# A change to a kernel

A Trainium2 kernel in Tile. Each change is traced through the code before it is run; then its result is given, and at the end why.

## The inputs

From the reference program:

~~~python
D_MODEL = 1024
BATCH = 1
SEQ = 256
DEPTH = 2
MIX_WIDTH = D_MODEL
M_HEADS = 4
M_HEAD_DIM = (MIX_WIDTH // 2) // M_HEADS
M_WIDTH = M_HEADS * M_HEAD_DIM
A_HEADS = 8
A_HEAD_DIM = (MIX_WIDTH - M_WIDTH) // A_HEADS
A_WIDTH = A_HEADS * A_HEAD_DIM
D_FF = 4 * D_MODEL
CONV_WIDTH = 5
M_CHUNK = 64
DILATED_PATTERNS = ((128, 1), (512, 4), (2048, 16))
BAND_BLOCK = 64
ROPE_THETA = 10000.0
NORM_EPS = 1e-6
NEG_INF = -1e30
IN_SPLITS = (M_WIDTH, M_WIDTH, M_WIDTH, M_WIDTH, 2 * M_HEADS, 2 * M_HEADS, A_WIDTH, A_WIDTH, A_WIDTH)
IN_WIDTH = 4 * M_WIDTH + 4 * M_HEADS + 3 * A_WIDTH
N_MIXERS = 2
POOL_WINDOWS = (2, 4, 8, 16)
POOL_GROUPS = len(POOL_WINDOWS)
POOL_GROUP_DIM = D_MODEL // POOL_GROUPS
N_HEADS = 16
N_KV_GROUPS = 4
HEADS_PER_GROUP = N_HEADS // N_KV_GROUPS
HEAD_DIM = D_MODEL // N_HEADS
Q_DIM = N_HEADS * HEAD_DIM
KV_DIM = N_KV_GROUPS * HEAD_DIM
N_BRANCHES = 3
IN_PROJ_DIM = Q_DIM + 2 * N_BRANCHES * KV_DIM + N_BRANCHES * N_HEADS
CMP_STRIDE = 16
def setup_inputs(seed=0):
    out = dict(first_inputs(seed))
    for name, value in second_inputs(seed + 1).items():
        if name != "x":
            out[name + "_2"] = value
    return out
def setup_inputs(seed=0):
    import zlib
    import numpy as np
    out = dict(_drawn_inputs(seed))
    spreads = {}
    factors = {'gate_i_b': 8.0,
     'head_norm_g': 3.848,
     'nsa_pe_k_2': 8.0,
     'nsa_w1_k_2': 3.085,
     'nsa_w2_k_2': 3.171,
     'nsa_pe_v_2': 3.909}
    for name, (base, spread) in spreads.items():
        noise = np.random.default_rng([zlib.crc32(name.encode()), seed]).standard_normal(out[name].shape)
        drawn = base * np.exp(spread * noise) if base else spread * noise
        out[name] = __import__('jax').numpy.asarray(drawn.astype(out[name].dtype))
    for name, factor in factors.items():
        out[name] = (out[name] * factor).astype(out[name].dtype)
    return out
~~~

## The kernel

This version passes the check below. Parts that the changes do not touch are left out, as marked.

~~~python
import math
from contextlib import ExitStack
import numpy as np
import concourse.bass as bass
import concourse.tile as tile
from concourse import mybir
from concourse.bass import ds
F32 = mybir.dt.float32
F32R = mybir.dt.float32r
BF16 = mybir.dt.bfloat16
I32 = mybir.dt.int32
AF = mybir.ActivationFunctionType
# ... lines 13 to 15 left out
KT = D // 128
# ... lines 17 to 41 left out
def _consts():
# ... lines 43 to 64 left out
    for g, w in enumerate(POOL_W):
# ... lines 66 to 101 left out
def wload(K, src, kt, n, cut=1):
# ... lines 103 to 109 left out
    K.line = [last] if K.line else []
    return v
def wsplit(K, v, kt, n, perm=None, cut=1):
# ... lines 113 to 116 left out
    for d, (h, l) in [(v[:, q], (hi[:, q], lo[:, q])) for q in part] if perm is None else [
# ... lines 118 to 120 left out
        with behind(K, list(K.hold) + K.hold_at.pop(K.loads - 1, [])):
            nc.scalar.activation(h, d, AF.Copy)
            K.lo.tensor_tensor(l, d, h.bitcast(F32), op=OP.subtract)
    return hi, lo
def behind(K, hold=None):
# ... lines 126 to 135 left out
class W:
    def __init__(self, K, src, kt, n, perm=None, per=None, cut=1):
# ... lines 138 to 140 left out
        for k0 in range(0, kt, per):
            q = min(per, kt - k0)
            self.parts.append(wsplit(K, wload(K, src[:, k0:k0 + q, :], q, n, cut), q, n, perm, cut))
# ... lines 144 to 146 left out
class Packed:
    def __init__(self, ap, per, k0=0, k1=None, n=slice(None)):
        self.ap, self.per, self.k0, self.n = ap, per, k0, n
    def __getitem__(self, at):
        _, k, n = at
        n = self.n if n == slice(None) else n
        b, o = divmod(self.k0 + k.start, self.per)
        q = k.stop - k.start
        if o + q > self.per:
            return Packed(self.ap, self.per, self.k0 + k.start, None, n)
# ... lines 157 to 160 left out
    nc.tensor.matmul(ps, l[0], r[0], start=start, stop=False)
    nc.tensor.matmul(ps, l[0], r[1], start=False, stop=False)
    nc.tensor.matmul(ps, l[1], r[0], start=False, stop=stop)
def bank(K, tag):
    return K.ps.tile([128, 512], F32, name=tag, tag=tag, bufs=K.banks[tag])
def any_bank(K):
    K.flip = not K.flip
    return bank(K, "mm" if K.flip else "mx")
def evac_hl(K, dst_hi, dst_lo, ps):
    return (K.nc.scalar.activation(dst_hi, ps, AF.Copy),
            K.nc.vector.tensor_tensor(dst_lo, ps, dst_hi.bitcast(F32), op=OP.subtract))
def transpose_hl(K, xT, src, t, nk, k0=0):
    for q in range(0, nk, 4):
        n = min(4, nk - q)
        ps = any_bank(K).rearrange("p (a b) -> p a b", a=4)
        for j in range(n):
            K.nc.tensor.transpose(ps[:, j, :], src[:, (q + j) * 128:(q + j + 1) * 128], K.ident)
        last = evac_hl(K, xT[:, k0 + q:k0 + q + n, 0, t * 128:(t + 1) * 128],
                       xT[:, k0 + q:k0 + q + n, 1, t * 128:(t + 1) * 128], ps[:, :n, :])
# ... lines 180 to 183 left out
def row_bc(K, pool, src, n, name=None, tag=None, tile=None):
# ... lines 185 to 188 left out
def rms_factor(K, x, fill=None):
# ... lines 190 to 195 left out
        K.last = [nc.scalar.activation(junk, x[:, h * 512:(h + 1) * 512], AF.Square, accum_out=ss[:, h:h + 1])]
# ... lines 197 to 205 left out
def layer_norm(K, pool, x, g, b, out, fill=None, done=None, hold=()):
# ... lines 207 to 209 left out
    with K.tc.high_priority():
# ... lines 211 to 219 left out
        for h in range(2):
            o = slice(h * 512, (h + 1) * 512)
            last = nc.vector.scalar_tensor_tensor(out[:, o], out[:, o], mv[:, 3:4], b[:, o], op0=OP.mult, op1=OP.add)
            if done is not None:
                done(h)
    return last
def out_rows(K, wo, yT, k0, nk, x, scale=None, ws=None, tiles=(0, 1)):
    ws = ws or [W(K, wo[:, q:q + 2, :], 2, 1024) for q in range(k0, k0 + nk, 2)]
    for t in tiles:
        for h in range(2):
            ps = bank(K, "mm")
            for n, w in enumerate(ws):
                gemm_tm(K, ps, w, h * 512, 512, yT, t, nk=2, k0=k0 + 2 * n, first=n == 0, last=n == len(ws) - 1)
# ... lines 233 to 252 left out
def gemm_cm(K, ps, w, c0, m, xT, nk=KT):
    for k in range(nk):
        mm3(K.nc, ps, w(k, c0, c0 + m), chan(xT, k), k == 0, k == nk - 1)
def gemm_tm(K, ps, w, c0, n, xT, t, nk=KT, k0=0, first=True, last=True):
    for k in range(nk):
        mm3(K.nc, ps, tok(xT, k0 + k, t), w(k, c0, c0 + n), first and k == 0, last and k == nk - 1)
# ... lines 259 to 261 left out
        K.nc.vector.scalar_tensor_tensor(o, o, scale, acc[t][h], op0=OP.mult, op1=OP.add)
# ... lines 263 to 265 left out
def down_chunk(K, acc, w, hT, nk, first, last, tiles=(0, 1)):
# ... lines 267 to 269 left out
def rope_cm(K, pool, ps, cos, sin, perm, out, name="rp", scale=1.0, tag="mm"):
    nc = K.nc
    n = ps.shape[1]
    if tag is None:
        sw = pool.tile([128, n], F32, name=name + "r", tag=name + "r", bufs=2)
        for q in range(4):
            nc.scalar.activation(sw[32 * q:32 * q + 32], ps[32 * (q ^ 1):32 * (q ^ 1) + 32], AF.Copy, scale=scale)
        nc.vector.scalar_tensor_tensor(out, ps, scale, cos, op0=OP.mult, op1=OP.mult)
# ... lines 278 to 281 left out
    nc.scalar.activation(raw, ps, AF.Copy, scale=scale)
# ... lines 283 to 293 left out
def dilated_half(K, pool, cst, qT, kT, v, yT, hq):
# ... lines 295 to 299 left out
    for hh in range(4):
        h = hq * 4 + hh
        pb = 64 * (h % 2)
        ps = bank(K, "acc")
# ... lines 304 to 316 left out
        else:
            nc.scalar.activation(pT, pt, AF.Copy)
# ... lines 319 to 327 left out
def rows_T(K, yT, src, nk, k0, tiles=(0, 1)):
    ps = bank(K, "mx")[:, :nk * 256].rearrange("p (k i) -> p k i", k=nk)
# ... lines 330 to 333 left out
    evac_hl(K, yT[:, k0:k0 + nk, 0, c], yT[:, k0:k0 + nk, 1, c], ps[:, :, c])
def conv_silu(K, pool, ps, taps, out):
    nc = K.nc
    y = pool.tile([128, 256], F32, name="cy", tag="rpr", bufs=2)
    nc.scalar.activation(out, ps, AF.Copy)
    nc.scalar.activation(y, out, AF.Copy, scale=taps(2))
# ... lines 340 to 347 left out
def gate_rows(K, pool, cst, gT, S):
    nc = K.nc
    ps = bank(K, "acc").rearrange("p (a b) -> p a b", a=2)
# ... lines 351 to 358 left out
    R = lambda q: gm if q == M else (ga if q < 4 else gb)[:36, q % 4, :]
    nc.gpsimd.memset(R(FC), 0.0)
    nc.gpsimd.memset(gm, 0.0)
    nc.vector.tensor_copy(R(LI), ps[:36, 0, :])
    nc.vector.tensor_copy(R(TMP2), ps[:36, 1, :])
    nc.scalar.activation(R(TMP), R(TMP2), AF.Abs)
    nc.scalar.activation(R(TMP), R(TMP), AF.Exp, scale=-1.0)
    nc.scalar.activation(R(TMP), R(TMP), AF.Ln, bias=1.0)
    nc.vector.tensor_scalar(R(LF), R(TMP2), 0.0, None, op0=OP.min)
    nc.vector.tensor_tensor(R(LF), R(LF), R(TMP), op=OP.subtract)
    for d in range(2):
        s = slice(32 * d, 32 * d + 4)
        v = (lambda a: a[s]) if d == 0 else (lambda a: a[s][:, ::-1])
        nc.vector.tensor_tensor_scan(v(R(FC)), v(one), v(R(LF)), 0.0, op0=OP.mult, op1=OP.add)
    nc.vector.tensor_tensor(R(G), R(LI), R(FC), op=OP.subtract)
    for d in range(2):
        s = slice(32 * d, 32 * d + 4)
        v = (lambda a: a[s]) if d == 0 else (lambda a: a[s][:, ::-1])
        nc.vector.tensor_tensor_scan(v(R(M)), v(one), v(R(G)), -BIG, op0=OP.mult, op1=OP.max)
    nc.vector.tensor_tensor(R(TMP), R(FC), R(M), op=OP.add)
    nc.scalar.activation(R(EN), R(TMP), AF.Exp, scale=-1.0)
    nc.vector.tensor_scalar(R(EN), R(EN), math.sqrt(128.0), None, op0=OP.mult)
    nc.vector.tensor_scalar(gm, gm, -1.0, None, op0=OP.mult)
    pt = bank(K, "acc")[:, :144].rearrange("p (q t c) -> p q t c", q=2, t=2)
    for q, src in enumerate((G, EN)):
        for t in range(2):
            nc.tensor.transpose(pt[:, q, t, :], R(src)[:, t * 128:(t + 1) * 128], K.ident[:36, :36])
    col = pool.tile([128, 2, 2, 36], F32, name="gcol", bufs=1)
    nc.vector.tensor_copy(col, pt)
    S.col, S.M = col, R(M)
def mlstm_head(K, pool, cst, qT, kT, v1, gs, S, yT, h):
# ... lines 390 to 415 left out
    for t in range(2):
# ... lines 417 to 429 left out
        nc.scalar.activation(o, po[:, 0, 0:128], AF.Copy, scale=dn[:, 0:1])
# ... lines 431 to 441 left out
def hybrid_layer(K, x, L, A, cst, prm, n2g, gbias, rs, wv, late, pool2, ahead):
    nc = K.nc
    w_in = rows_kt(A["w_in"][L])
    with ExitStack() as es:
# ... lines 446 to 452 left out
        def proj_tm(c, each):
            w = W(K, w_in[:, :, c:c + 512], KT, 512)
            for t in range(2):
                ps = bank(K, "mm")
# ... lines 457 to 459 left out
        for t in range(2):
            rms_scale(K, x[:, t, :], rs[t], g1, xn[:, t, :])
            K.hold = transpose_hl(K, xT, xn[:, t, :], t, KT)
            ps = bank(K, "mm")
            gemm_tm(K, ps, wv, 0, 512, xT, t)
            nc.scalar.activation(v1[:, t, :, 0:128], ps.rearrange("p (h d) -> p h d", h=4), AF.Copy)
# ... lines 466 to 468 left out
        ps = bank(K, "mm")[:16, :256]
        gemm_cm(K, ps, wg, 0, 16, xT)
        gT = pool.tile([16, 256], F32, name="gT")
        nc.scalar.activation(gT, ps, AF.Identity, bias=gbias[:, L:L + 1])
        S = Ctx()
        gate_rows(K, pool, cst, gT, S)
        K.hold = []
# ... lines 476 to 482 left out
        def mlstm_qk(n):
            w = W(K, w_in[:, :, n * 512:(n + 1) * 512], KT, 512) if n else wq
            for b in range(4):
                ps = bank(K, "mm")[:, :256]
# ... lines 487 to 494 left out
        def attn_qk(n, hq):
            c = (2064, 2576)[n] + hq * 256
            w = W(K, w_in[:, :, c:c + 256], KT, 256)
            for b in range(2):
                ps = bank(K, "mm")[:, :256]
                gemm_cm(K, ps, w, b * 128, 128, xT)
                rope_cm(K, pool, ps, cst("cos"), cst("sin"), cst("perm"), qk[n][:, hq * 2 + b, :],
                        scale=-0.125 if n == 0 else 1.0, tag=None if n else "mm")
# ... lines 503 to 509 left out
        proj_tm(3088, lambda t, ps: nc.scalar.activation(av[:, t, :], ps, AF.Copy))
# ... lines 511 to 524 left out
    for q in range(4):
        ps = bank(K, "acc").rearrange("p (k i) -> p k i", k=2)
# ... lines 527 to 530 left out
        for j in range(2):
            k = 2 * q + j
            g = n2g[:, L * 8 + k:L * 8 + k + 1]
            K.hold = [nc.scalar.activation(xT[:, k, 0, :], ps[:, j, :], AF.Copy, scale=g),
# ... lines 535 to 545 left out
        K.hold = K.hold if f == 0 else []
# ... lines 547 to 566 left out
    ahead = ahead(pool)
# ... lines 568 to 573 left out
    return rs, ahead
def pool_ahead(K, A, pool):
    nc = K.nc
    P = Ctx()
# ... lines 578 to 582 left out
    P.w = wsplit(K, raw, KT, 256)
    P.fg = row_bc(K, pool, A["final_g"], D, "fg")
    pc = pool.tile([128, C2.shape[1]], F32, name="poolc")
    nc.sync.dma_start(pc, A["c2"])
    P.amat = pc.rearrange("p (s g t) -> p s g t", s=2, g=4)
    P.g = row_bc(K, pool, A["ln_g_2"][0, 0], D, "lng")
    P.b = row_bc(K, pool, A["ln_b_2"][0, 0], D, "lnb")
    return P
def pool_mix(K, x, rs, P, pool):
    nc = K.nc
    (hi, lo), fg, amat, g, b = P.w, P.fg, P.amat, P.g, P.b
# ... lines 594 to 598 left out
    ps = [any_bank(K).rearrange("p (q t) -> p q t", q=2) for _ in range(4)]
# ... lines 600 to 604 left out
    K.hold = []
# ... lines 606 to 627 left out
        K.lo = nc.gpsimd
        for c, K.hold in zip((0, FF2), hold):
            w.append(W(K, wg[:, :, c:c + 256], KT, 256))
        K.lo = nc.vector
# ... lines 632 to 675 left out
        K.hold = []
# ... lines 677 to 682 left out
def causal_group(K, pool, diag, q, k, v, po, tiles):
# ... lines 684 to 686 left out
    for i in range(4):
        ps = pt = bank(K, "acc")
# ... lines 689 to 700 left out
        else:
            nc.scalar.activation(pT[:, c0:c1], pt[:, c0:c1], AF.Copy)
# ... lines 703 to 707 left out
def gated(K, pool, yg, po, r, first, tiles=(0, 1)):
# ... lines 709 to 711 left out
        K.nc.vector.tensor_tensor(yg, po, bc(r, 64), op=OP.mult)
        return
    tmp = pool.tile([128, 2, 4, 64], F32, name="ntmp", bufs=2)[:, s]
    K.nc.vector.tensor_tensor(tmp, po, bc(r, 64), op=OP.mult)
    K.nc.vector.tensor_tensor(yg, yg, tmp, op=OP.add)
def compressed_pair(K, pool, cst, qT, gp, kcb, vcb, gcol, yg, first):
    nc = K.nc
    ps = bank(K, "acc").rearrange("p (t a i n) -> p t a i n", t=2, a=2, i=4)
# ... lines 720 to 740 left out
    nc.scalar.activation(pcT, pt, AF.Copy)
# ... lines 742 to 748 left out
def nsa_layer(K, x, A, route):
    nc = K.nc
    with ExitStack() as es:
# ... lines 752 to 764 left out
        hold, K.hold = K.hold, []
# ... lines 766 to 768 left out
        def value(n, t):
            ps = bank(K, "mm")[:, :256]
            gemm_tm(K, ps, wkv[n], 256, 256, xT, t)
            nc.scalar.activation(vv[n][:, t].rearrange("p g d -> p (g d)"), ps, AF.Copy)
# ... lines 773 to 779 left out
        def keys(n):
            for b in range(2):
                ps = bank(K, "mm")[:, :256]
                gemm_cm(K, ps, wkv[n], b * 128, 128, xT)
                rope_cm(K, pool, ps, cos, sin, perm, kT[n][:, b, :], tag="mx")
        def gates():
            w = W(K, w_in[:, :, 2560:2608], KT, 48)
            ps = bank(K, "mm")[:48, :256]
# ... lines 788 to 794 left out
        def queries(gp):
            w = W(K, w_in[:, :, gp * 512:(gp + 1) * 512], KT, 512,
                  perm=lambda o: o.rearrange("p (i a d) -> p a i d", a=2, d=64))
            for i in range(4):
                ps = bank(K, "mm")[:, :256]
# ... lines 800 to 802 left out
        def hidden(n):
# ... lines 804 to 808 left out
            for q in range(2):
                ps = bank(K, "mm")[:, :256]
                gemm_cm(K, ps, w, n * 256 + q * 128, 128, xT)
                nc.scalar.activation(rb[:, q, :], ps, AF.Copy)
            blk = pool.tile([128, 16, 4, 15], F32, name="blk", bufs=1)
            for g in range(4):
                pd = bank(K, "mm")[:, :256]
# ... lines 816 to 824 left out
            ph = bank(K, "mm")[:, :60]
# ... lines 826 to 835 left out
        def compressed():
# ... lines 837 to 841 left out
            pk = bank(K, "mm")[:, :60]
# ... lines 843 to 849 left out
            for g in range(4):
                pv = bank(K, "mm")[:15, :64]
# ... lines 852 to 854 left out
        def causal(g, yg, first, tiles=(0, 1), branches=(0, 1)):
# ... lines 856 to 873 left out
        K.hold = []
# ... lines 875 to 896 left out
        S = Route(K, A) if route else None
# ... lines 898 to 904 left out
        self.tile, self.at = tile, 0
# ... lines 906 to 913 left out
class Route:
    def __init__(self, K, A):
        nc = K.nc
        self.K, self.off, n = K, {}, C4.shape[1]
# ... lines 918 to 921 left out
        K.line = [nc.sync.dma_start(self.w, A["router"])]
        self.cst = lambda q: ct[:O4[q][1], O4[q][0]:O4[q][0] + O4[q][2]]
        onsu = K.xp.tile([128, 256], F32R, name="onsu", tag="junk")
        self.on, self.su = onsu[:, :128], onsu[:, 128:]
        nc.scalar.activation(self.on, self.cst("su"), AF.Identity, scale=0.0, bias=1.0)
        nc.scalar.activation(self.su, self.cst("su"), AF.Copy)
# ... lines 928 to 930 left out
    def choose(self, x, t):
        K, nc, sc, w, xT, lg, rk, Q = self.K, self.K.nc, self.sc, self.w, self.xT, self.lg, self.rk, self.Q
        for q in range(2):
# ... lines 934 to 938 left out
            nc.scalar.activation(o, ps, AF.Copy)
        ps = bank(K, "acc")[:, :8]
# ... lines 941 to 959 left out
        K, nc, Q, m = self.K, self.K.nc, self.Q, self.msk
# ... lines 961 to 971 left out
def route_order(K, pool, S):
# ... lines 973 to 1003 left out
    R = wide(pool, 48, 192 + 64, name="R").rearrange("p (a b) -> p a b", a=6)
    for q in range(6):
        nc.vector.tensor_tensor(gt, ge, Q[:, q:q + 1, :].to_broadcast([128, 8, 8]), op=OP.mult)
        nc.vector.tensor_reduce(R[:, q, :], gt, axis=AX.X, op=OP.add)
    ri = pool.tile([1, 17], I32, name="ri")
    nc.vector.tensor_copy(ri[:, 0:16], R[0:1, 0:2, :].rearrange("p a b -> p (a b)"))
    ov = sc(9)[0:1]
    nc.vector.tensor_tensor(ov[:, 0:8], R[0:1, 1, :], cst("lim")[0:1, :], op=OP.is_gt)
    nc.vector.tensor_reduce(ov[:, 8:9], ov[:, 0:8], axis=AX.X, op=OP.max)
    nc.vector.tensor_copy(ri[:, 16:17], ov[:, 8:9])
    cw = pool.tile([128, 8, 2, 2], F32R, name="cw")
    for t in range(2):
        nc.vector.tensor_copy(cw[:, :, t, 0], R[:, 4 + t, :])
        nc.vector.tensor_tensor(cw[:, :, t, 1], R[:, 4 + t, :], cw[:, :, t, 0].bitcast(F32), op=OP.subtract)
    return R, ri, cw
class Tile:
    def __init__(self, s0, kind):
# ... lines 1021 to 1023 left out
        self.xg, self.P, self.sb, self.sg, self.hT = None, None, False, {}, {}
    def take(self, o):
        self.xg, self.PT, self.cs = o.xg, o.PT, o.cs
def buffer(K, pool, name, i, shape, dt, bufs):
    b = K.boxes.get(name)
    return b[i % len(b)] if b else pool.tile(shape, dt, name=name, bufs=bufs)
def select(K, pool, R, p, tl, tiles=(0, 1)):
    nc = K.nc
    if tl.P is None:
        tl.P = pool.tile([128, 2, 128], F32, name="P", bufs=2)
        tl.Pr = pool.tile([128, 2, 128], F32R, name="Pr", bufs=2)
    m = tl.m
    src = K.iota[:, None, :m].to_broadcast([128, 128 // m, m])
    for t in tiles:
        K.last = nc.vector.tensor_scalar(tl.P[:, t, :].rearrange("p (a b) -> p a b", b=m), src, float(tl.s0),
                                R[:, 2 + t, p:p + 1], op0=OP.add, op1=OP.is_equal)
    if 1 in tiles:
        K.last = nc.vector.tensor_copy(tl.Pr, tl.P)
def gather(K, pool, x, R, cw, p, tl, n):
    gather_x(K, pool, x, R, p, tl, n)
    gather_w(K, pool, cw, p, tl, n)
def gather_x(K, pool, x, R, p, tl, n, between=None):
# ... lines 1046 to 1049 left out
    xg = buffer(K, pool, f"xg{n}", 0, *([[128, KT, m], F32] if tl.full else [[128, KT, m // 64, 128], F32R]), dbl)
    if between is None:
        if tl.P is None:
            select(K, pool, R, p, tl)
        steps = [(k, t) for k in range(KT) for t in range(2)]
    else:
        select(K, pool, R, p, tl, [0])
        K.hold_at[K.loads + 2] = [K.last]
        steps = [(k, t) for t in range(2) for k in range(KT)]
    ps = {}
    hold = []
    for k, t in steps:
        if between is not None and (k, t) == (4, 0):
            hold = [between()]
            select(K, pool, R, p, tl, [1])
        if t == 0 and k % 4 == 0:
            ps[k] = bank(K, "mm")[:, :4 * m].rearrange("p (a b) -> p a b", a=4)
        k0 = k - k % 4
        with behind(K, hold):
            nc.tensor.matmul(ps[k0][:, k % 4, :], x[:, t, k * 128:(k + 1) * 128], tl.P[:, t, :m],
# ... lines 1070 to 1073 left out
        if tl.full:
            nc.scalar.activation(xg[:, k0:k0 + 4, :], ps[k0], AF.Copy)
        elif half:
            evac_hl(K, xg[:, k0:k0 + 4, 0, 0:64], xg[:, k0:k0 + 4, 0, 64:128], ps[k0])
        else:
            evac_hl(K, xg[:, k0:k0 + 4, 0, :], xg[:, k0:k0 + 4, 1, :], ps[k0])
    tl.xg = xg
def gather_w(K, pool, cw, p, tl, n):
    nc = K.nc
    dbl = 2 if n == 0 else 1
    Pr = tl.Pr
    pp = bank(K, "mm")
    for t in range(2):
        nc.tensor.matmul(pp[:, t * 128:(t + 1) * 128], Pr[:, t, :], K.identr, start=True, stop=True)
    for t in range(2):
        nc.tensor.matmul(pp[:, 256:258], Pr[:, t, :], cw[:, p, t, :], start=t == 0, stop=t == 1)
    tl.PT = pool.tile([128, 256], F32R, name=f"PT{n}", bufs=dbl)
    K.flip8 = (K.flip8 + 1) % 8
    tl.cs = K.cs[:, K.flip8:K.flip8 + 1]
    nc.scalar.activation(tl.PT, pp[:, 0:256], AF.Copy)
    nc.vector.tensor_reduce(tl.cs, pp[:, 256:258], axis=AX.X, op=OP.add)
# ... lines 1095 to 1103 left out
def fold(K, pool, a, ps, m=64):
    K.nc.scalar.activation(a, ps[64:128, :], AF.Copy)
    K.nc.vector.tensor_tensor(a, ps[0:64, :], a, op=OP.add)
    if m == 32:
        b = pool.tile([32, 512], F32, name="fq")
        K.nc.scalar.activation(b, a[32:64], AF.Copy)
# ... lines 1110 to 1113 left out
        self.p, self.tiles = p, [Tile(*t) for t in tiles]
        self.static = 0 if p == 0 else None
        self.full = self.tiles[0].full
def run_experts(K, pool, A, x, R, ri, cw, y, experts, hook=None, last=False):
    nc = K.nc
    NF = FE // 512
    def begin(E):
# ... lines 1121 to 1126 left out
        E.gu = [Packed(gu[c], 4) for c in range(2 * NF)]
        E.dn = Packed(A["moe_dn"][ds(e, 1)].rearrange("o b p (k n) -> (o b) p k n", k=2), 2)
        for n, tl in enumerate(E.tiles):
            tl.n, tl.g = (f"l{E.p}", "l") if tl.full else (n, n)
        enter(E, 0)
    def enter(E, n):
        if E.tiles[n].xg is None:
            gather(K, pool, x, R, cw, E.p, E.tiles[n], E.tiles[n].n)
    def up1(E, f):
        w = (Raw if E.full else W)(K, E.gu[f], KT, 512)
        for tl in E.tiles:
            ps = bank(K, "mm")
            for k in range(KT):
                if tl.full:
                    G = 128 // tl.m
                    prod_full(K, tl, ps, k % G, tl.xg[:, k], w(k, 0, 512), k < G, k >= KT - G)
                else:
                    prod(K, tl, ps, tl.xg[:, k], w(k, 0, 512), k == 0, k == KT - 1)
# ... lines 1145 to 1147 left out
    def up2(E, f):
        w = (Raw if E.full else W)(K, E.gu[NF + f], KT, 512)
        for tl in E.tiles:
            ps = bank(K, "mm")
            for k in range(KT):
                if tl.full:
                    G = 128 // tl.m
                    prod_full(K, tl, ps, k % G, tl.xg[:, k], w(k, 0, 512), k < G, k >= KT - G)
                else:
                    prod(K, tl, ps, tl.xg[:, k], w(k, 0, 512), k == 0, k == KT - 1)
# ... lines 1158 to 1160 left out
    def mid(E, f):
        for tl in E.tiles:
# ... lines 1163 to 1166 left out
            pt = bank(K, "mm")[:, :4 * m].rearrange("p (a b) -> p a b", a=4)
# ... lines 1168 to 1176 left out
    def down(E, f):
        w = (Raw if E.full else W)(K, E.dn[:, f * 4:f * 4 + 4, :], 4, 1024)
        for tl in E.tiles:
# ... lines 1180 to 1191 left out
            if tl.sb:
                if f == 0:
                    a = buffer(K, pool, "sacc", 0, [128, D], F32, 1)
                    tl.acc = [a[:, 0:512], a[:, 512:1024]]
                for h in range(2):
                    ps = bank(K, "mm")
# ... lines 1198 to 1211 left out
        tl, = E.tiles
# ... lines 1213 to 1217 left out
            combine(tl, [h])
    def weigh(tl, halves=(0, 1)):
        if K.weighed is not None and K.weighed[0] is not tl:
            K.weighed[1]()
        K.weighed = tl, lambda: combine(tl, halves)
        a, b = K.ye
        for h in halves:
            o = slice(h * 512, (h + 1) * 512)
            nc.scalar.activation(a[:, o], tl.acc[h], AF.Copy, scale=tl.cs)
            nc.vector.scalar_tensor_tensor(b[:, o], tl.acc[h], tl.cs, a[:, o].bitcast(F32),
                                           op0=OP.mult, op1=OP.subtract)
        tl.y = a, b
    def combine(tl, halves=(0, 1)):
        if K.weighed is None or K.weighed[0] is not tl:
            return
        K.weighed = None
        a, b = tl.y
        for t in range(2):
            for h in halves:
                o = slice(h * 512, (h + 1) * 512)
                ps = bank(K, "mm")
                nc.tensor.matmul(ps, tl.PT[:, t * 128:(t + 1) * 128], a[:, o], start=True, stop=False)
                nc.tensor.matmul(ps, tl.PT[:, t * 128:(t + 1) * 128], b[:, o], start=False, stop=True)
                nc.vector.tensor_tensor(y[:, t, o], ps, y[:, t, o], op=OP.add)
    def settle():
        if late:
            combine(late.pop(0))
        if late:
            weigh(late[0])
    steps = [(E, f) for E in experts for f in range(NF)]
    late, begun = [], set()
    N = len(steps)
    for i in range(N + 2):
        for E, f in steps[i:i + 3]:
            if id(E) not in begun:
                begun.add(id(E))
                begin(E)
        if i < N:
            E, f = steps[i]
            if f == 0:
                for n in range(1, len(E.tiles)):
                    enter(E, n)
            up1(E, f)
            yield E, f
        if hook is not None:
            hook(i)
        if 1 <= i <= N:
            mid(*steps[i - 1])
        settle()
        if i < N:
            up2(E, f)
            yield E, f
        if i >= 2:
            E, f = steps[i - 2]
            if last and i == N + 1:
                finish(E, f)
                break
            down(E, f)
            if f == NF - 1:
                while late:
                    settle()
                late = list(E.tiles)
                weigh(late[0])
            yield E, f
    while late:
        settle()
def moe_layer(K, x, A, out, ps1, S):
    nc = K.nc
    with ExitStack() as es:
        pool = es.enter_context(K.tc.tile_pool(name="moe", reuse_waits="tile", bufs=1))
        K.cs, K.flip8 = pool.tile([128, 8], F32, name="cs"), 0
        K.identr = pool.tile([128, 128], F32R, name="identr")
        K.iota = pool.tile([128, 128], F32, name="iota")
        F0, F1 = (0, "f"), (128, "f")
        H = lambda s0: (s0, "h")
        NF = FE // 512
        with K.tc.tile_pool(name="exp", reuse_waits="tile", bufs=1) as ep:
            ps1.close()
            K.ps = es.enter_context(K.tc.tile_pool(name="psx", reuse_waits="tile", bufs=1,
                                                   space=bass.MemoryType.PSUM))
# ... lines 1298 to 1304 stand in the diff
            E = [Expert(p, t) for p, t in enumerate(([F0], [F0, H(128)], [F0], [F0], [F0], [(0, "s")], [(0, "q")], [(0, "q")]))]
            gather_x(K, ep, x, S.Q, 0, E[0].tiles[0], 0, lambda: S.place(1))
            K.hold_at[K.loads + 3] = [K.last]
            R, ri, cw = route_order(K, pool, S)
            nc.vector.tensor_copy(K.identr, K.ident)
            gather_w(K, ep, cw, 0, E[0].tiles[0], 0)
            y = K.xTp.tile([128, 2, D], F32, name="y", tag="xT0")
            ye = K.xTp.tile([128, 2, D], F32R, name="ye", tag="xT1")
            K.ye, K.weighed = (ye[:, 0], ye[:, 1]), None
            for t in range(2):
# ... lines 1315 to 1330 stand in the diff
                    p, n = ahead[i - 3]
# ... lines 1332 to 1341 stand in the diff
                    done += 1
            for _ in light:
                pass
            over = nc.values_load(ri[0:1, 16:17], min_val=0, max_val=1)
            with K.tc.If(over > 0):
                K.line = []
                rest = ((0, F1), (1, H(192)), (2, F1), (3, H(128)), (5, H(64)), (6, H(32)), (7, H(32)))
                for _ in go([Expert(p, [t]) for p, t in rest]):
                    pass
        with K.tc.tile_pool(name="fin", reuse_waits="tile", bufs=1) as fp:
            g = row_bc(K, fp, A["ln_g_2"][1, 1], D, "lng")
            b = row_bc(K, fp, A["ln_b_2"][1, 1], D, "lnb")
            o = fp.tile([128, 2, D], F32, name="o")
            hold = []
            for t in range(2):
                def store(h):
                    c = slice(h * 512, (h + 1) * 512)
                    nc.sync.dma_start(out[0, t * 128:(t + 1) * 128, c], o[:, t, c])
                hold = [layer_norm(K, fp, y[:, t, :], g, b, o[:, t, :], None, store, hold)]
def build(tc, A, out, stage=None):
    nc = tc.nc
    K = Ctx()
    K.lo = nc.vector
    K.tc, K.nc, K.hold, K.hold_at, K.spare, K.loads, K.line, K.boxes = tc, nc, [], {}, {}, 0, [], {}
    with ExitStack() as es:
        K.cons = es.enter_context(tc.tile_pool(name="cons", reuse_waits="tile", bufs=1))
        K.xp = es.enter_context(tc.tile_pool(name="xp", reuse_waits="tile", bufs=1))
        K.raw = es.enter_context(tc.tile_pool(name="raw", reuse_waits="tile", bufs=5))
        K.hl = es.enter_context(tc.tile_pool(name="hl", reuse_waits="tile", bufs=4))
        dense = es.enter_context(ExitStack())
        K.xTp = dense.enter_context(tc.tile_pool(name="xT", reuse_waits="tile", bufs=1))
        K.banks, K.flip = {"mm": 2, "mx": 2, "acc": 4}, False
        K.ident = K.cons.tile([128, 128], F32, name="ident")
        nc.scalar.dma_start(K.ident, A["ident"])
        half = K.cons.tile([128, 4], F32, name="mhalf")
        K.mhalf = half[:, 0:1]
        nc.vector.memset(K.mhalf, -0.5)
        nc.scalar.activation(half[:, 1:2], K.mhalf, AF.Square)
        ps1 = es.enter_context(ExitStack())
        K.ps = ps1.enter_context(tc.tile_pool(name="ps", reuse_waits="tile", bufs=4, space=bass.MemoryType.PSUM))
        x = K.xp.tile([128, 2, D], F32, name="x", tag="x")
        for t in range(2):
            with tc.high_priority():
                nc.sync.dma_start(x[:, t, :], A["x"][0, t * 128:(t + 1) * 128, :])
        if stage in (None, "hyb", "pool"):
            rs = [rms_factor(K, x[:, t, :]) for t in range(2)]
        with ExitStack() as ms:
            mlp = lambda: ms.enter_context(tc.tile_pool(name="mlp", reuse_waits="tile", bufs=1))
            if stage in (None, "hyb"):
                cp = ms.enter_context(tc.tile_pool(name="c1", reuse_waits="tile", bufs=1))
                ct = cp.tile([128, C1.shape[1]], F32, name="c1")
                cst = lambda n: (sel if n in O0 else ct)[:(O0 | O1)[n][1], (O0 | O1)[n][0]:(O0 | O1)[n][0] + (O0 | O1)[n][2]]
                prm = K.cons.tile([128, 80], F32, name="prm")
                sel = K.cons.tile([128, 72], F32, name="sel")
                n2g = K.cons.tile([128, 16], F32, name="n2g")
                gb = half[:16, 2:4]
                def consts():
                    nc.sync.dma_start(gb, A["gate_b"])
                    nc.sync.dma_start(prm, A["conv"])
                    nc.sync.dma_start(sel, A["c0"])
                    nc.sync.dma_start(ct, A["c1"])
                    nc.sync.dma_start(n2g, A["n2g"])
                    nc.vector.tensor_scalar(prm, prm, 0.5, None, op0=OP.mult)
                with ExitStack() as m0:
                    rs, wv = hybrid_layer(K, x, 0, A, cst, prm, n2g, gb, rs, None, consts,
                                          lambda: m0.enter_context(tc.tile_pool(name="mlp0", reuse_waits="tile", bufs=1)),
                                          lambda pool: first_weights(K, A, 1) if stage is None else None)
                if stage is None:
                    pools = []
                    mlp1 = lambda: pools.append(mlp()) or pools[0]
                    rs, ahead = hybrid_layer(K, x, 1, A, cst, prm, n2g, gb, rs, wv, lambda: None, mlp1,
                                             lambda pool: pool_ahead(K, A, pool))
                    scaled = pool_mix(K, x, rs, ahead, pools[0])
            elif stage == "pool":
                pool = mlp()
                scaled = pool_mix(K, x, rs, pool_ahead(K, A, pool), pool)
        if stage in (None, "pool"):
            ffn_layer(K, x, A, scaled)
        S = None
        if stage in (None, "nsa"):
            x, S = nsa_layer(K, x, A, stage is None)
        if stage in (None, "moe"):
            if S is None:
                S = Route(K, A)
# ... lines 1426 to 1448 left out
def kernel(**inputs):
# ... lines 1450 to 1453 left out
    for name, a in arrays_of(inputs).items():
# ... lines 1455 to 1461 left out
~~~

## The check

Each version is built for the chip and then run in the instruction-level simulator with its race detector on. The run must end, and the outputs must be finite and agree with the reference within bounds. A version can fail by a data race, a semaphore race, a deadlock, NaN or inf, wrong values, a read of memory that it has not written, or a refusal by the build. The simulator fills memory that was never written with NaN and refuses most reads of bytes that still belong to an earlier tile. Tile gives a tile its slot at its first write; tiles of one tag take their slots in the order in which the code first writes them, while other ready work may be reordered; a deadlock over slots is found when the kernel is built. The race detector takes semaphore waits and drains, with what follows from them, as order. Queue order serves between TensorE's matmuls and transposes, except in the row-tile case below; on another engine it does not order a compute instruction's write after an earlier compute instruction's read, whatever the distance. It also counts as data races, when nothing orders them, two engines on one PSUM bank and 32-partition quadrant, reads included; two matmuls from different row tiles of one tiling mode into one bank and quadrant; and two Pool instructions in which different Q7 cores both read or both write the same 16 partitions, the cores being counted from each operand's start partition. A wait on an engine's compute instruction covers its earlier compute instructions. Most reads of SBUF or PSUM bytes last written under another tensor's name are refused, padding included.

## Change 1, to the kernel above

~~~diff
--- before.py
+++ after.py
@@ -1298,7 +1298,7 @@
             K.banks = {"mm": 4, "acc": 4}
             spare = [("xg0", 2), ("more", 1), ("box0", 1), ("box1", 1), ("box2", 1)]
             for q in range(44):
-                for n in range(q > 0, 5 if q < 2 else 2):
+                for n in range(q > 0, (5, 4)[q] if q < 2 else 2):
                     K.spare[K.loads + 7 + 9 * q + n] = lambda n=n: ep.tile(
                         [128, 2048], F32, name=f"spare{n}", tag=spare[n][0], bufs=spare[n][1])
             nc.vector.tensor_copy(K.iota, S.cst("iota"))
@@ -1315,16 +1315,35 @@
                 nc.vector.tensor_scalar(y[:, t, :], x[:, t, :], ALPHA, None, op0=OP.mult)
             go = lambda *a: run_experts(K, ep, A, x, R, ri, cw, y, *a)
             E[1].tiles[1].sb = True
-            ahead = [(1, 0), (1, 1), (5, 0), (6, 0), (7, 0)]
+            ahead = [(1, 0), (1, 1)]
+            slots = {6: 0, 7: 32, 5: 64}
+            def few():
+                b = ep.tile([128, 2048], F32, name="box2", tag="box2")
+                xg = b[:, 0:1024].rearrange("p (k m) -> p k m", m=128)
+                K.boxes["sgl"] = [b[:, c:c + 512] for c in (1024, 1536)]
+                P = b[:, 1536:1792].rearrange("p (t m) -> p t m", t=2)
+                for p, c in slots.items():
+                    tl = E[p].tiles[0]
+                    select(K, ep, R, p, tl)
+                    for t in range(2):
+                        nc.vector.tensor_copy(P[:, t, c:c + tl.m], tl.P[:, t, :tl.m])
+                    gather_w(K, ep, cw, p, tl, f"l{p}")
+                    tl.xg = xg[:, :, c:c + tl.m]
+                for k0 in range(0, KT, 4):
+                    ps = bank(K, "mm").rearrange("p (a b) -> p a b", a=4)
+                    for k in range(k0, k0 + 4):
+                        for t in range(2):
+                            nc.tensor.matmul(ps[:, k % 4, :], x[:, t, k * 128:(k + 1) * 128], P[:, t, :],
+                                             start=t == 0, stop=t == 1)
+                    nc.scalar.activation(xg[:, k0:k0 + 4, :], ps, AF.Copy)
             def boxes():
-                b = [ep.tile([128, 2048], t, name=f"box{n}", tag=f"box{n}") for n, t in enumerate((F32R, F32, F32))]
-                g = [b[1][:, c:c + 512] for c in range(0, 2048, 512)]
+                b = [ep.tile([128, 2048], t, name=f"box{n}", tag=f"box{n}") for n, t in enumerate((F32R, F32))]
                 K.boxes["xg1"] = [b[0][:, 0:1024].rearrange("p (k o m) -> p k o m", o=1, m=128)]
                 K.boxes["hT1"] = [b[0][:, c:c + 512].rearrange("p (k o m) -> p k o m", o=1, m=128) for c in (1024, 1536)]
-                K.boxes["sg1"], K.boxes["sgl"], K.boxes["sacc"] = g[0:2], g[2:4], [b[2][:, 0:1024]]
-                for p, c, m in ((5, 1024, 64), (6, 1536, 32), (7, 1792, 32)):
-                    K.boxes[f"xgl{p}"] = [b[2][:, c:c + KT * m].rearrange("p (k m) -> p k m", m=m)]
+                K.boxes["sg1"], K.boxes["sacc"] = [b[1][:, c:c + 512] for c in (0, 512)], [b[1][:, 1024:2048]]
             def hook(i):
+                if i == 2:
+                    few()
                 if i == 4:
                     boxes()
                 if 3 <= i < len(ahead) + 3:
@@ -1332,10 +1351,10 @@
                     select(K, ep, R, p, E[p].tiles[n])
                 if 4 <= i < len(ahead) + 4:
                     p, n = ahead[i - 4]
-                    gather(K, ep, x, R, cw, p, E[p].tiles[n], f"l{p}" if p > 1 else n)
-            light, done, due = go([E[5], E[6], E[7]]), 0, 0.0
-            rate = (0.4, 1.35, 0.45, 0.45, 0.45)
-            for q, (e, f) in enumerate(go([E[q] for q in (0, 1, 2, 3, 4)], hook, True)):
+                    gather(K, ep, x, R, cw, p, E[p].tiles[n], n)
+            light, done, due = go([E[6], E[7], E[5]]), 0, 0.0
+            rate = (0.4, 1.4, 0.48, 0.48, 0.48)
+            for e, f in go([E[q] for q in (0, 1, 2, 3, 4)], hook, True):
                 if E[5].tiles[0].xg is not None:
                     due += rate[e.p]
                 while done < int(due) and next(light, None):
~~~

### Trace

1. The hunks, in order.
 - Spare loop: the upper bound goes from 5 to 4 for `q == 1`. The key `K.loads + 20` (tag `box2`) disappears; the `q == 0` keys stay.
 - `ahead` keeps only (1,0) and (1,1). `slots` gives columns 0 to 31 (p=6), 32 to 63 (p=7), 64 to 127 (p=5).
 - New `few()`: takes tag `box2` (bufs 1), with xg at 0:1024, `sgl` at 1024 and 1536, and P at 1536:1792. It uses `mm` banks and tags P, Pr, PTl5 to PTl7.
 - `boxes()`: box0 and box1 only; `sacc` moves to box1 1024:2048.
 - `hook`: `few()` at i == 2; boxes at i == 4 as before.
 - `gather` of the ahead list uses plain `n`; the light order becomes 6, 7, 5; the rates change.

2. Column layout in `few`. The old diff lines give m = 64 for p=5 and 32 for p=6 and p=7. P is filled at 0:32, 32:64 and 64:128, so all 128 columns for both t are written before the matmuls read them. Each product writes `ps[:, k % 4, :]`, 128 fp32, four to a bank, and each pair opens with `start=t == 0`. The groups in a bank are opened and closed one after another, so a later start clears bits only of groups that are complete. No loss there.

3. Does `sgl[1]` (1536:2048) destroy P while it is read? P is read only by the `few` matmuls. The sgl write comes later in the same tile under the same name, so the tracker orders write after read. Sound.

4. `gather_w` for the light tiles: `tl.Pr` comes from `select`, whose default tiles include 1, so `tensor_copy(tl.Pr, tl.P)` runs. P and Pr have bufs=2. The third select (p=5) needs a slot whose readers are the copies and `gather_w` of p=6, all traced earlier. It frees. `tl.P[:, t, :tl.m]` is a written range.

5. Slots on tag `box2`: who else writes it? `K.spare[K.loads + 7 + 9 * q + n]` with q=0, n=4 gives key base+11, a tile `spare4` with `tag=spare[n][0]`, that is `box2`, bufs 1. Where is load 11 relative to `few()`?

6. Loads per call. `up1` and `up2` build W over `E.gu[f]`-style Packed with per 4 and KT=8, n=512. A [128,2048] raw tile holds 4 k, so two loads each. `down` has 4 k at 1024 columns, Packed per 2: two loads. Lines 103 to 109 and 138 to 140 are left out, but `K.hold_at.pop(K.loads - 1, [])` after `wload` shows that the counter rises by one for each load and that keys name the load's index from zero.
 - Between the spare loop and `go`, printed calls are `gather_x`, `route_order`, `gather_w`; none printed calls `wload`.
 - i=0: up1 loads 0,1; up2 loads 2,3.
 - i=1: loads 4,5 and 6,7 (7 is the first spare).
 - i=2: up1 loads 8,9, then yield, then `hook(2)`.
 - `few()` runs here, after load 9.
 - i=2 continues: up2 loads 10, 11; down loads 12, 13.

7. Does light work shift this count before `few`? `due` grows only when `E[5].tiles[0].xg is not None`, which is first set in `few`. So no light load precedes it, and load 11 certainly comes after `few()`.

8. Test the count on the passing version. There i=2 and i=3 take six loads each, so after i=3 the count is 20; i=4 up1 is loads 20, 21; then `boxes()`. The last `box2` key was 20, just before it, and light began only after its gather at i=6. The count fits. The new code removed key 20 because it falls after i=2, yet key 11 also falls after the new `few()`. If the spare lookup used the index after the increment, key 11 would hit load 10, still in that up2, after `few()`.

9. Consequence, in code order on `box2`: first the box2 tile of `few`, first written by `nc.vector.tensor_copy(P[:, t, c:...])`; next `spare4`, first written by the DMA of load 11. With one buffer, `spare4` waits until the last reader of the `few` tile. Those readers include the up matmuls of light experts 6, 7 and 5 through `tl.xg = xg[:, :, c:c + tl.m]`, plus the `sgl` users. Light is driven one step at a time by the main loop after load 11, and ends far later.

10. Can light finish without load 11? Perhaps its DMAs could be reordered before it, so test it. Load 11 is the second half of `up2(E0, 2)`, split by `wsplit` into the shared `hl` pool with four buffers. Later heavy splits (12, 13, …) are first written after the split of load 11 in the same tag order, so they stall. Their raw tiles are then never released; there are five raw buffers. Light advances by `due`, about 0.4 to 1.4 steps for each heavy yield, and each heavy yield brings two loads. Three light experts take several yields each, so more than five stalled heavy loads stand between light's loads in raw order. Light therefore cannot get its weights. The cycle is: load 11 waits for box2, box2 waits for light, light waits for raw slots, those wait for the split of load 11. Whether `Raw` uses `hl` is left out; the raw tag closes the cycle either way.

11. Remaining places. `box0` and `box1` keys 9, 10, 18, 19: with light loads added after i=2 the counter moves faster, so 18 and 19 are passed before `boxes()` at i == 4, where even heavy loads alone reach 22. `sacc` at box1 1024:2048 and `sg1` at 0:1024 do not overlap. `xg1` and `hT1` are unchanged. `[128,1024]` for `sacc` matches its use. In the `If` block, `buffer` finds `sgl` in `K.boxes`, and box2 stays the same tile, which makes its release later still.

12. Weighing. The arithmetic of `few`, its P, its banks and its boxes holds. The `spare4` tile on key base+11 is requested after the long-lived box2 tile of `few` on a one-buffer tag, and every schedule keeps the order of first writes within the tag. That is certain and is met at build, before any value is computed. The forecast is a slot deadlock found when the kernel is built. The residual doubt is in the unprinted `wload`.

Verdict before the run: it deadlocks (chance of passing: 10 in 100).

### Result

The version deadlocked.

~~~text
DeadlockException: Deadlock detected!
Tile spare4_10107 (needed by I-10108, InstDMACopy from kernel.py::109) is waiting for a slot of tag 'box2' of pool 'exp' (bufs=1); all of that tag's slots are held by box2_10027.
Tile P_12172 (needed by I-12174, InstTensorScalarPtr from kernel.py::1038) is waiting for a slot of tag 'P' (without tag= or offset=, a tile's tag is its name) of pool 'exp' (bufs=2); all of that tag's slots are held by P_10244, P_10392.
If the tiles on a line above must be live at the same time, raise bufs= for their tag or give some of them another tag.
  line 1477, in kernel: with tile.TileContext(nc, schedule_with_timeline_sim=True) as tc:
~~~

## Why change 1 failed

Another version passed the same check. Against the failing version:

~~~diff
--- before.py
+++ after.py
@@ -1342,7 +1342,7 @@
                 K.boxes["hT1"] = [b[0][:, c:c + 512].rearrange("p (k o m) -> p k o m", o=1, m=128) for c in (1024, 1536)]
                 K.boxes["sg1"], K.boxes["sacc"] = [b[1][:, c:c + 512] for c in (0, 512)], [b[1][:, 1024:2048]]
             def hook(i):
-                if i == 2:
+                if i == 3:
                     few()
                 if i == 4:
                     boxes()
~~~

The message names `spare4_10107` waiting for tag `box2` (bufs=1), held by `box2_10027`. The spare loop still registers `spare4` for `q == 0`, `n == 4`, key `K.loads + 7 + 4`, that is base+11. Main steps i=0 and i=1 take four loads each and i=2 `up1` takes two, ten in all, when `hook(2)` calls `few()`. So `few()` first writes `box2`, and the load of key +11 asks for the tag afterwards.

That load feeds `up2` of E[0]. The box2 tile stays live through `tl.xg = xg[:, :, c:c + tl.m]` and `sgl`, which the light experts use much later. Their weights come after the heavy ones in the shared tags, so neither side moves. Tile takes first writes of one tag in code order, so reordering cannot help. The line on tag `P` is likely a consequence: its two holders are probably the tiles of E[1], since their numbers follow that of `spare4_10107`.

`if i == 3:` moves `few()` behind 16 loads (4 + 4 + 6 + 2). The spare tile then comes first and is released once its load is split. No later `box2` key remains, so this cures the cycle. In the original kernel the last key, +20, also preceded `boxes()` at i == 4.

On a chip. The build stops while the instructions are being ordered, so no program exists and nothing reaches a chip.

The trace in hindsight. The cause was reached; steps 5 to 9 decided it by counting loads against key +11 and noticing that removing key +20 left one behind. In step 11 the remark that `buffer` finds `sgl` in the `If` block does not fit the code: its experts are of kinds "f" and "h", whose split `xg` layouts (`xg1` serves an "h" tile) mark tiles that are not `full`, so their `tl.g` is the tile's index and not "l". Step 6's "keys name the load's index from zero" rested on the unprinted body of `wload`. Either that reading or the alternative that step 8 allowed for puts `spare4_10107` behind `few()`. Step 10's route through `hl` and `raw` was partly a guess, and the message prints neither tag; it shows only the box2 wait and one on `P`. The result settles that light work cannot finish and free box2 first.

To carry over. When a long-lived tile on a one-buffer tag is moved earlier, count the loads up to its new place and check that every spare tile keyed to that tag is first written before it, including keys that the change left alone.
